# A change to a kernel

A Trainium2 kernel in raw Bass. Each change is traced through the code before it is run; then its result is given, and at the end why.

## The inputs

From the reference program:

~~~python
D_MODEL = 1024
BATCH = 1
SEQ = 256
DEPTH = 2
CHUNK = 64
Q_BLOCK = 128
ROPE_BASE = 10000.0
EPS = 1e-6
MLA_HEADS = 8
MLA_NOPE = 64
MLA_ROPE = 32
MLA_V = 64
MLA_Q_LORA = 256
MLA_KV_LORA = 128
FOX_HEADS = 8
FOX_DIM = 64
RET_HEADS = 4
RET_QK = 256
RET_V = 512
N_GROUPS = 4
EXPERTS_PER_GROUP = 8
N_EXPERTS = N_GROUPS * EXPERTS_PER_GROUP
TOP_K = 2
D_EXPERT = 512
MOE_BLOCK = 128
N_EVEN = (DEPTH + 1) // 2
N_ODD = DEPTH // 2
EVEN_IN = MLA_Q_LORA + MLA_KV_LORA + MLA_ROPE + 3 * FOX_HEADS * FOX_DIM + FOX_HEADS
EVEN_MIX = MLA_HEADS * MLA_V + FOX_HEADS * FOX_DIM
ODD_IN = 2 * RET_HEADS * RET_QK + 2 * RET_HEADS * RET_V
ODD_MIX = RET_HEADS * RET_V
kernel_name = 'hybrid_mla_fox_retention_hmoe'
_drawn_inputs = setup_inputs
def setup_inputs(seed: int = 0) -> dict:
    key = jax.random.key(seed)
    ks = jax.random.split(key, 24)
    nrm = lambda k, shape, fan_in: jax.random.normal(k, shape, jnp.float32) * (fan_in ** -0.5)
    gain = lambda k, shape: 1.0 + 0.02 * jax.random.normal(k, shape, jnp.float32)
    return {
        'x': jax.random.normal(ks[0], (BATCH, SEQ, D_MODEL), jnp.float32),
        'ln_mix_e': gain(ks[1], (N_EVEN, D_MODEL)),
        'w_in_e': nrm(ks[2], (N_EVEN, D_MODEL, EVEN_IN), D_MODEL),
        'ln_q_e': gain(ks[3], (N_EVEN, MLA_Q_LORA)),
        'w_uq_e': nrm(ks[4], (N_EVEN, MLA_Q_LORA, MLA_HEADS * (MLA_NOPE + MLA_ROPE)), MLA_Q_LORA),
        'ln_kv_e': gain(ks[5], (N_EVEN, MLA_KV_LORA)),
        'w_ukv_e': nrm(ks[6], (N_EVEN, MLA_KV_LORA, MLA_HEADS * (MLA_NOPE + MLA_V)), MLA_KV_LORA),
        'b_f_e': 3.0 + 0.5 * jax.random.normal(ks[7], (N_EVEN, FOX_HEADS), jnp.float32),
        'w_out_e': nrm(ks[8], (N_EVEN, EVEN_MIX, D_MODEL), EVEN_MIX),
        'ln_mix_o': gain(ks[9], (N_ODD, D_MODEL)),
        'w_in_o': nrm(ks[10], (N_ODD, D_MODEL, ODD_IN), D_MODEL),
        'w_out_o': nrm(ks[11], (N_ODD, ODD_MIX, D_MODEL), ODD_MIX),
        'ln_ffn': gain(ks[12], (DEPTH, D_MODEL)),
        'w_rg': nrm(ks[13], (DEPTH, D_MODEL, N_GROUPS), D_MODEL),
        'b_rg': 0.01 * jax.random.normal(ks[14], (DEPTH, N_GROUPS), jnp.float32),
        'w_re': nrm(ks[15], (DEPTH, D_MODEL, N_EXPERTS), D_MODEL),
        'b_re': 0.01 * jax.random.normal(ks[16], (DEPTH, N_EXPERTS), jnp.float32),
        'w_gate': nrm(ks[17], (DEPTH, N_EXPERTS, D_MODEL, D_EXPERT), D_MODEL),
        'w_up': nrm(ks[18], (DEPTH, N_EXPERTS, D_MODEL, D_EXPERT), D_MODEL),
        'w_down': nrm(ks[19], (DEPTH, N_EXPERTS, D_EXPERT, D_MODEL), D_EXPERT),
        'ln_f': gain(ks[20], (D_MODEL,)),
    }
def setup_inputs(seed=0):
    import zlib
    import numpy as np
    out = dict(_drawn_inputs(seed))
    spreads = {}
    factors = {'ln_q_e': 3.503, 'ln_f': 8.715, 'b_rg': 3.245, 'b_re': 3.544}
    for name, (base, spread) in spreads.items():
        noise = np.random.default_rng([zlib.crc32(name.encode()), seed]).standard_normal(out[name].shape)
        drawn = base * np.exp(spread * noise) if base else spread * noise
        out[name] = __import__('jax').numpy.asarray(drawn.astype(out[name].dtype))
    for name, factor in factors.items():
        out[name] = (out[name] * factor).astype(out[name].dtype)
    return out
~~~

## The kernel

This version passes the check below. Parts that the changes do not touch are left out, as marked.

~~~python
import concourse.bass as bass
from concourse import mybir
from contextlib import ExitStack
import numpy as np
F32 = mybir.dt.float32
F32R = mybir.dt.float32r
I32 = mybir.dt.int32
ACT = mybir.ActivationFunctionType
ALU = mybir.AluOpType
AX = mybir.AxisListType
P = 128
SEQ = 256
# ... lines 13 to 25 left out
NR = GROUPS + EXPERTS
# ... lines 27 to 52 left out
    def at(self, name):
        return self.names.index(name) + 1
# ... lines 55 to 89 left out
def build(nc, x_in, w_in_e, ln_q_e, w_uq_e, ln_kv_e, w_ukv_e, w_out_e,
          w_out_o, w_gate, w_up, w_down, ln_f, gains_turned, w_router, b_small, units_o, consts, consts_odd, out):
    ctx = ExitStack()
    with ctx:
# ... lines 94 to 106 left out
        def at(floats, name, shape, dt=F32):
            return nc.alloc_sbuf_tensor_at(name, shape, dt, offset=base + 4 * floats)[tuple(slice(None) for _ in shape)]
# ... lines 109 to 204 left out
        lg = forget[:, 0:2 * NR].rearrange("p (c n) -> p c n", c=TC)
# ... lines 206 to 247 left out
        dve_s = sem("dve_steps")
# ... lines 249 to 267 left out
        def norm_steps(e):
            chunks = range(TC)
            transposed = [f"{e}:xT{i}" for i in range(4)]
            if e in ("ffn0", "ffn1"):
                copies = (lambda b: [f"{e}:raw{b}"]) if e == "ffn1" else (lambda b: [])
                return {"dve": [f"{e}:xn{b}" for b in range(4)] + [f"{e}:sums", f"{e}:rs", f"{e}:lg"],
# ... lines 274 to 292 left out
        router_pe = lambda l: ([f"st{l}", f"tr{l}:0", f"lg{l}", f"tr{l}:1", f"tr{l}:2", f"tr{l}:3"] + (["raw"] if l else [])
                               + [f"ct{l}", f"rk{l}"])
        PE = Steps(N["mix0"]["pe"] + ["Z0", "Z1", "RR", "QF0", "CQ", "CK", "QF1", "QA0", "QB0", "QA1", "QB1",
                                      "KN0", "KN1", "KN2", "KN3", "VM0", "VM1", "KF0",
                                      "QT0", "QT1", "QT2", "QT3"] + att_pe + [f"OUT0:{b}" for b in range(4)]
                   + router_pe(0) + router_pe(1))
# ... lines 299 to 313 left out
        V = Steps(N["mix0"]["dve"] + ["RR", "zlog", "ms4", "cqn", "kpe", "CK", "QF0", "QF1", "logf",
                                      "rope0", "rope1", "KN1", "KN3", "VM1", "KF0", "QT1", "QT3"] + att_dve
                  + N["ffn0"]["dve"] + router_dve(0) + N["mix1"]["dve"]
                  + N["ffn1"]["dve"] + router_dve(1) + N["fin"]["dve"])
# ... lines 318 to 505 left out
        def _(pe):
# ... lines 507 to 762 left out
                beside(a)
                pe.wait_ge(pool_s, G.at(f"n{a}"))
                if a == 0:
                    pe.wait_ge(dve_s, V.at("QT3"))
                else:
                    pe.wait_ge(act_s, A.at(f"p{a - 1}"))
                for k in range(3):
                    last = nc.tensor.transpose(wk[2][:, k * P:(k + 1) * P], prob[:, a % DEEP, k * P:(k + 1) * P], ident)
                last.then_inc(pe_s, PE.done(f"T{a}"))
                if a < 14:
                    scores(a + 2)
                if a and a % 2 == 0:
                    weigh(a // 2 - 1)
            for b in range(2):
                even_out(1, b, 2)
            weigh(7)
            for b in range(2, 4):
                even_out(1, b, 2)
            for b in range(4):
                even_out(1, b, 3).then_inc(pe_s, PE.done(f"OUT0:{b}"))
            def experts(l):
                m = M[l]
                e_ = f"ffn{l}"
                pe.wait_ge(router_in, 16)
                opened = set()
                def stream(j, i, weights, moving, last=False):
                    rows_ = slice(32 * j, 32 * j + weights.shape[-1])
                    ins = nc.tensor.matmul(wk[i][rows_, 0:SEQ], weights, moving, start=(i, j) not in opened, stop=last,
                                           skip_group_check=True)
                    opened.add((i, j))
                    return ins
                def squares_of(k, j):
                    stream(j, 1, C("row4"), sq[:, k // 2, (k % 2) * SEQ:(k % 2 + 1) * SEQ])
                def experts_of(k, j):
                    return stream(j, 0, wr[:, l, k, GROUPS:], xnT[:, k, :])
                def groups_of(k, j):
                    return stream(j, 1, wr[:, l, k, 0:GROUPS], xnT[:, k, :])
                for b in range(2):
                    pe.wait_ge(act_s, A.at(f"{e_}:sq{b}"))
                    pe.wait_ge(dve_s, V.at(f"{e_}:xn{b}"))
                for part in (squares_of, experts_of, groups_of):
                    for k in range(4):
                        part(k, k)
                for b in range(2, 4):
                    pe.wait_ge(act_s, A.at(f"{e_}:sq{b}"))
                    squares_of(2 * b, 0)
                    squares_of(2 * b + 1, 1)
                    pe.wait_ge(dve_s, V.at(f"{e_}:xn{b}"))
                    experts_of(2 * b, 2)
                    experts_of(2 * b + 1, 3)
                    groups_of(2 * b, 0)
                    last = groups_of(2 * b + 1, 1)
                last.then_inc(pe_s, PE.done(f"st{l}"))
                row_banks = (2, 3, 0, 2)
                def turn_rows(n):
                    for i in range(4):
                        last = nc.tensor.transpose(wk[row_banks[n]][:, i * P:(i + 1) * P],
                                                   xnT[:, 4 * (n % 2) + i, tok(n // 2)], ident)
                    last.then_inc(pe_s, PE.done(f"tr{l}:{n}"))
                turn_rows(0)
                pe.wait_ge(act_s, A.at(f"{e_}:sums"))
                pe.wait_ge(dve_s, V.at(f"{e_}:sums"))
                for c in range(TC):
                    nc.tensor.matmul(wk[1][:, c * 64:c * 64 + 32], sums[:, 0, tok(c)], C("pick"), start=True, stop=True)
                    last = nc.tensor.matmul(wk[1][:, c * 64 + 32:c * 64 + 40], sums[:, 1, tok(c)], C("pick")[:, 0:8],
                                            start=True, stop=True)
                last.then_inc(pe_s, PE.done(f"lg{l}"))
                turn_rows(1)
                turn_rows(2)
                pe.wait_ge(act_s, A.at(f"{e_}:xs0"))
                turn_rows(3)
                if l == 1:
                    pe.wait_ge(act_s, A.at(f"{e_}:raw3"))
                    for c in range(TC):
                        for half in range(2):
                            for i in range(4):
                                last = nc.tensor.matmul(acc[2 * c + half][:, i * P:(i + 1) * P],
                                                        raw[:, 4 * half + i, tok(c)], ident, is_transpose=True,
                                                        start=(i == 0), stop=False, skip_group_check=True)
                    last.then_inc(pe_s, PE.done("raw"))
# ... lines 843 to 851 stand in the diff
                nc.tensor.matmul(wk[3][:, 0:32], all_ones, a_[0], start=True, stop=False)
                nc.tensor.matmul(wk[3][:, 0:32], all_ones, a_[1], start=False, stop=True).then_inc(pe_s, PE.done(f"ct{l}"))
                nc.tensor.matmul(wk[1][:, 0:32], C("tri"), a_[0], start=True, stop=True)
# ... lines 855 to 861 stand in the diff
                    for k in range(4):
                        last = nc.tensor.matmul(dst[:, k * SLOTS:(k + 1) * SLOTS], gu[:, k * P:(k + 1) * P], C("pick"),
                                                start=True, stop=True)
                    return last
                pe.wait_ge(rounds_set[l], 1)
                nr = pe.value_load(rounds[0:1, l:l + 1], min_val=1, max_val=ROUNDS)
                def group(it, r, last_group):
                    def here(idx):
                        pe.wait_ge(moe_here[l][moe_slot(l, idx)], it * (16 * LOADS) + 16 * (idx // RING + 1))
                    def combine(quad, experts_=4, chunks=range(TC)):
                        pe.wait_ge(m["y_copied"], (it * PER + 4 * quad) * 2 + (1 + 2 * experts_))
                        pe.wait_ge(m["g_copied"], it * 2 + (quad + 2))
                        rows = slice(0, 32 * experts_)
                        if l == 0:
                            for j in range(4 * chunks[0], 4 * chunks[-1] + 4):
                                last = nc.tensor.matmul(turned_total[j], ye[rows, j * P:(j + 1) * P], gT[rows, :],
                                                        start=False, stop=False, skip_group_check=True)
                            if experts_ == 4:
                                last.then_inc(m["combined"], 1)
                            return
                        for c in chunks:
                            for hf in range(2):
                                last = nc.tensor.matmul(acc[2 * c + hf][:, :], gT[rows, tok(c)],
                                                        ye[rows, hf * 512:(hf + 1) * 512],
                                                        start=False, stop=False, skip_group_check=True)
                            if experts_ == 4:
                                last.then_inc(m["combined0" if c == 0 else "combined"], 1)
                    def spread_last_gates():
                        for c in range(TC):
                            for j in range(4):
                                last = nc.tensor.matmul(wk[1][32 * j:32 * j + 32, tok(c)], gsel[:, c, PER - 1, :],
                                                        ident, start=True, stop=True)
                        last.then_inc(m["g_last_ready"], 1)
                    def combine_last():
                        pe.wait_ge(m["y_copied"], (it * PER + PER) * 2 + 1)
                        pe.wait_ge(m["g_last_copied"], r + 1)
                        if l == 0:
                            for i in range(2):
                                for b in range(4):
                                    rows = slice(32 * b, 32 * b + 32)
                                    last = nc.tensor.matmul(turned_total[2 * b + i], y_last[rows, i * P:(i + 1) * P],
                                                            g_last[rows, :], start=False, stop=False,
                                                            skip_group_check=True)
                                    if i:
                                        last.then_inc(m[f"bank{b}"], 1)
                            pe.wait_ge(m["bank3"], r + 1)
                            pe.sem_inc(m["combined"], 1)
                            return
                        for turn in range(2):
                            if turn:
                                pe.wait_ge(m["last_half_combined"], r * 4 + 4)
                            for c in range(TC):
                                for j in ((c + turn) % 2, (c + turn) % 2 + 2):
                                    rows = slice(32 * j, 32 * j + 32)
                                    last = nc.tensor.matmul(
                                        acc[2 * c + j // 2][:, (j % 2) * 256:(j % 2 + 1) * 256], g_last[rows, tok(c)],
                                        y_last[rows, :], start=False, stop=False, skip_group_check=True)
                                    if turn == 0:
                                        last.then_inc(m["last_half_combined"], 1)
                                if turn:
                                    last.then_inc(m["combined0" if c == 0 else "combined"], 1)
                    for e in range(PER):
                        n_ = it * PER + e
                        quad = e // 4
                        if e % 4 == 0:
                            pe.wait_ge(m["sel_ready"], it * 2 + (quad + 1))
                            pe.wait_ge(m["g_copied"], it * 2 + (quad + 1))
                            for half in range(2):
                                b = wk[2 - half]
                                for k in range(4):
                                    for c in range(TC):
                                        last = nc.tensor.matmul(
                                            b[:, k * P:(k + 1) * P], rows[:, c, 4 * half + k, :],
                                            sel[:, c, 4 * quad:4 * quad + 4, :].rearrange("p e s -> p (e s)"),
                                            start=(c == 0), stop=(c == TC - 1))
                                last.then_inc(m["gath_ready"], 1)
                        xe = xg[:, :, (e % 4) * SLOTS:(e % 4 + 1) * SLOTS]
                        final = last_group and e == PER - 1
                        def weights_of(part):
                            here(3 * e + part)
# ... lines 942 to 1117 left out
        def _(act):
# ... lines 1119 to 1257 left out
            def experts(l, arrived):
                m = M[l]
                e_ = f"ffn{l}"
                for b in range(4):
                    arrived(b)
                    nc.scalar.activation(sq[:, b, :], acc[b], ACT.Square).then_inc(act_s, A.done(f"{e_}:sq{b}"))
                    if l == 1:
                        act.wait_ge(dve_s, V.at(f"{e_}:xn{b}"))
                        nc.scalar.activation(raw[:, 2 * b:2 * b + 2, :], acc[b].rearrange("p (k t) -> p k t", k=2), ACT.Copy
                                             ).then_inc(act_s, A.done(f"{e_}:raw{b}"))
                act.wait_ge(pe_s, PE.at(f"st{l}"))
                nc.scalar.activation(sums[:, 1, :], wk[1][:, 0:SEQ], ACT.Copy).then_inc(act_s, A.done(f"{e_}:sums"))
                act.wait_ge(pe_s, PE.at(f"lg{l}"))
                nc.scalar.activation(std, wk[1][:, 0:2 * 64].rearrange("p (c n) -> p c n", c=TC)[:, :, NR], ACT.Sqrt,
                                     scale=1.0 / D, bias=eps[:, 0:1]).then_inc(act_s, A.done(f"{e_}:std"))
                act.wait_ge(dve_s, V.at(f"{e_}:rs"))
                for n, bank in enumerate((2, 3, 0, 2)):
                    c, half = n // 2, n % 2
                    act.wait_ge(pe_s, PE.at(f"tr{l}:{n}"))
                    nc.scalar.activation(rows[:, c, :, half * 64:(half + 1) * 64].rearrange("p k a -> p a k"),
                                         wk[bank][:, :].rearrange("p (a k) -> p a k", k=DC), ACT.Copy,
                                         scale=rstd[:, c:c + 1]).then_inc(act_s, A.done(f"{e_}:xs{n}"))
# ... lines 1280 to 1430 left out
        def _(dve):
# ... lines 1432 to 1592 left out
            def experts(l):
                m = M[l]
                e_ = f"ffn{l}"
                dve.wait_ge(gains_in, 16)
                for b in range(4):
                    dve.wait_ge(act_s, A.at(f"{e_}:sq{b}"))
                    tt(xnT[:, 2 * b:2 * b + 2, :], acc[b].rearrange("p (k t) -> p k t", k=2),
                       gains[:, 1 + 2 * l, 2 * b:2 * b + 2, None].broadcast_to([P, 2, SEQ]), ALU.mult
                       ).then_inc(dve_s, V.done(f"{e_}:xn{b}"))
                dve.wait_ge(pe_s, PE.at(f"st{l}"))
                nc.vector.tensor_copy(sums[:, 0, :], wk[0][:, 0:SEQ]).then_inc(dve_s, V.done(f"{e_}:sums"))
                dve.wait_ge(act_s, A.at(f"{e_}:std"))
                nc.vector.reciprocal(rstd, std).then_inc(dve_s, V.done(f"{e_}:rs"))
                dve.wait_ge(dve_s, V.at(f"{e_}:rs"))
                for c in range(TC):
                    last = stt(lg[:, c, :], wk[1][:, c * 64:c * 64 + NR], rstd[:, c:c + 1], br[:, l, :],
                               ALU.mult, ALU.add)
                last.then_inc(dve_s, V.done(f"{e_}:lg"))
                dve.wait_ge(dve_s, V.at(f"{e_}:lg"))
                ea = lg[:, :, 0:EXPERTS].rearrange("p c (g j) -> p c g j", g=GROUPS)
                gl = lg[:, :, EXPERTS:]
# ... lines 1614 to 1858 left out
~~~

## The check

Each version is built for the chip and then run in the instruction-level simulator with its race detector on. The run must end, and the outputs must be finite and agree with the reference within bounds. A version can fail by a data race, a semaphore race, a deadlock, NaN or inf, wrong values, a read of memory that it has not written, or a refusal by the build. The simulator fills memory that was never written with NaN and refuses most reads of bytes that still belong to an earlier tile. The race detector takes semaphore waits and drains, with what follows from them, as order. Queue order serves between TensorE's matmuls and transposes, except in the row-tile case below; on another engine it does not order a compute instruction's write after an earlier compute instruction's read, whatever the distance. It also counts as data races, when nothing orders them, two engines on one PSUM bank and 32-partition quadrant, reads included; two matmuls from different row tiles of one tiling mode into one bank and quadrant; and two Pool instructions in which different Q7 cores both read or both write the same 16 partitions, the cores being counted from each operand's start partition. A wait on an engine's compute instruction covers its earlier compute instructions. Most reads of SBUF or PSUM bytes last written under another tensor's name are refused, padding included.

## Change 1, to the kernel above

~~~diff
--- before.py
+++ after.py
@@ -843,9 +843,8 @@
                 def keep_running(bank, n, cols):
                     for _ in range(n):
                         nc.tensor.matmul(wk[bank][:, 0:cols], ident, small[:, 0:cols], start=True, stop=True)
-                if l == 0:
-                    pe.wait_ge(dve_s, V.at(f"{e_}:lg"))
-                    keep_running(1, 2, 512)
+                pe.wait_ge(dve_s, V.at(f"{e_}:lg"))
+                keep_running(1, 3 if l == 0 else 1, 512)
                 pe.wait_ge(act_s, A.at(f"{e_}:xs1"))
                 pe.wait_ge(dve_s, V.at(f"asg{l}"))
                 a_ = [asg[:, c, :, :].rearrange("p g j -> p (g j)") for c in range(TC)]
@@ -855,7 +854,7 @@
                 nc.tensor.matmul(wk[1][:, 32:64], C("tri"), a_[1], start=True, stop=False)
                 nc.tensor.matmul(wk[1][:, 32:64], all_ones, a_[0], start=False, stop=True).then_inc(pe_s, PE.done(f"rk{l}"))
                 pe.wait_ge(act_s, A.at(f"{e_}:xs3"))
-                keep_running(0, 2, 256)
+                keep_running(0, 4, 256)
                 for n in ("y_ready", "combined"):
                     pe.sem_inc(m[n], 1)
                 def turn(dst):
~~~

### Trace

1. Hunk 1: for both layers PE now waits on `V.at(f"{e_}:lg")` and runs `keep_running(1, …, 512)`. That is three matmuls at l=0 (two before) and one at l=1 (none before), each into all of `wk[1]`, with stationary `ident` and moving `small[:, 0:512]`. Hunk 2: after `xs3` the filler into `wk[0][:, 0:256]` goes from two matmuls to four. No increment, shape or tensor is added.

2. Who still needs `wk[1]` at l=1? PE writes logits at columns 0-39 and 64-103, incrementing `lg1`. Before that, ACT read the streamed sums from `wk[1][:, 0:SEQ]`, and PE waited on `ffn1:sums` before overwriting them. After `lg1`, ACT reads column NR for `std`, and DVE reads the logits in two `stt` calls. The increment `lg` sits on the second `stt`, and a wait on it covers the first.

3. Does the DVE wait also cover ACT's read? DVE's order is: wait on `std`, reciprocal incrementing `rs`, wait on `rs`, then the two `stt`. So `lg` follows the completion of `std`. PE has also waited on `ffn1:xs0` before `turn_rows(3)`, and that is a later ACT step than `std`. Both readers of bank 1 are finished when the filler writes.

4. Can the new wait at l=1 close a cycle? DVE's `lg` needs ACT's `std`, which needs PE's `lg1`. PE issued `lg1` before `tr1:1`. ACT reaches `std` after its squares, the four `raw` copies and `sums`. Those need DVE's `xn` steps and `st1`, which PE has already issued. PE's intermediate waits, `xs0` and `raw3`, come from the same earlier work. DVE's path from `sums` to `lg` has no wait on `raw`, `ct1` or `rk1`. The wait is satisfiable.

5. Do step counts shift? `keep_running` has no `then_inc`, and `router_pe(1)` stays `st, tr0, lg, tr1, tr2, tr3, raw, ct, rk`. `V.at` only looks up a value; DVE already increments at `ffn1:lg`. Each semaphore value seen by other engines is unchanged.

6. What becomes of bank 1 afterwards? The `tri` product goes to columns 0:32 with `start=True`. The pair into 32:64 begins with `start=True` and then accumulates `all_ones` with `start=False`. The filler ran entirely before these, and matmuls complete in program order. Its `start=True` marks bits over the bank, but the first matmul of each later group clears them. The 0:32 group is already complete when the 32:64 group clears bits, and its data stays. The ranks are unaffected, and ACT's or DVE's reads of `rk1` wait on PE steps issued after the filler.

7. Is the filler a legal matmul? 512 fp32 columns are exactly one 2 KiB bank. The same call with the same operands is in the l=0 branch, so the extent lies inside `small` and its dtype builds. `ident` takes all 128 rows, so this is a full row tile, like the neighbouring transposes and logit matmuls. No second row tile comes onto bank 1.

8. Are the bytes of `small` valid at l=1? Columns 0:256 are already read at l=1 by the bank-0 filler. Columns 256:512 are read by the filler at l=0 but newly by it at l=1. A reuse of that memory in the odd mixer, or a write to it in the second router, would matter. The allocation of `small` and the writers of these columns are in left-out lines. Nothing printed in the DVE or ACT router parts writes these columns, so no fault can be shown.

9. Hunk 2: `wk[0]` was last read by DVE `sums`, which PE waited on before `lg`, and by ACT `xs2` out of bank 0. `pe.wait_ge(act_s, A.at(f"{e_}:xs3"))` covers `xs2`, since `xs3` is a later ACT step. No printed engine access touches bank 0 between the second and fourth filler. The following `pe.sem_inc` on `y_ready` and `combined` keeps its counts; it may issue while fillers are in flight, exactly where it already stood after a filler. As far as printed, `combined` is otherwise incremented behind matmuls into `acc`; its consumers are left out. For `y_ready` the consumer is left out. PE's own later writes to bank 0 are in queue order, and a reader of those waits on their increment.

10. At l=0 the third filler into bank 1 follows two identical ones behind the same wait, so no new ordering question appears.

11. Weighing: the riskiest new access is the l=1 write of the whole of `wk[1]`. It is closed by `pe.wait_ge(dve_s, V.at(f"{e_}:lg"))` together with DVE's own wait on `std`. The remaining doubt is the unseen lifetime of `small[:, 256:512]` and the unseen reader of `y_ready`. The filler results are never used, so values should stay the same. The forecast is a pass.

Verdict before the run: it passes the check (chance of passing: 84 in 100).

### Result

The version passed the check. It also gave the right result on a Trainium2 chip.

## Why change 1 passed

A near version failed with a data race:

~~~text
PsumBankConflict: PSUM bank conflict (core 0): PE WRITE(wk1) and the earlier DVE READ(wk1) both use PSUM bank 5, partitions 0-31, and nothing orders them: the earlier instruction is DVE instruction #527 and engine PE is only synchronized with DVE instructions through #525.
[cut]
~~~

From that version to this one:

~~~diff
--- before.py
+++ after.py
@@ -844,6 +844,5 @@
                     for _ in range(n):
                         nc.tensor.matmul(wk[bank][:, 0:cols], ident, small[:, 0:cols], start=True, stop=True)
-                if l == 0:
-                    pe.wait_ge(dve_s, V.at(f"{e_}:lg"))
+                pe.wait_ge(dve_s, V.at(f"{e_}:lg"))
                 keep_running(1, 3 if l == 0 else 1, 512)
                 pe.wait_ge(act_s, A.at(f"{e_}:xs1"))
~~~

The place most easily broken is the filler at l=1. It writes all 512 columns of `wk[1]`, while DVE still reads the logits from `wk[1][:, c * 64:c * 64 + NR]` in two `stt` calls.

Earlier PE waits do not cover these. `pe.wait_ge(act_s, A.at(f"{e_}:xs0"))` reaches, through ACT's wait on `rs`, only DVE's reciprocal. ACT's `std` read of the bank is covered by the same chain. The unconditional `pe.wait_ge(dve_s, V.at(f"{e_}:lg"))` adds the missing order: `lg` is incremented by the last `stt`, and the wait covers the earlier one.

The near version kept this wait under `if l == 0:` but ran `keep_running(1, 3 if l == 0 else 1, 512)` for both layers. Its message names a PE write to `wk1` against a DVE read of `wk1`, instruction #527, with PE synchronized only through #525. That fits one of the l=1 `stt` reads, with #525 likely the reciprocal; the message does not name the source lines. The later `asg` wait comes after the filler and cannot protect it.

The deciding rule, two engines on one PSUM bank and 32-partition quadrant needing order, is in the message and in the Trainium skill's PSUM page, which reports `PSUM_COLLISION` on silicon. The near version on a chip is not run.

The trace in hindsight. The forecast was right. Steps 2 and 3 decided it: they list both readers of bank 1 and close them with `lg` on the second `stt` and the chain through `std` and `rs`. Step 8 rested on left-out lines for `small[:, 256:512]`, and step 9 on the left-out consumer of `y_ready`. The clean check settles both in the simulator: no race and no read of unwritten or stale bytes was reported there. Step 4's finding that the new wait closes no cycle is also borne out by the run ending. The trace did not note that `xs0` alone would stop at the reciprocal, which is why the wait is indispensable at l=1.

To carry over. When a filler matmul into a PSUM bank is extended to another loop trip or layer, check that the wait for the bank's last reader runs on that trip too, and that an indirect wait through another engine reaches that reader rather than an earlier step.
